# Shortening the critical path to the triangular inverse in the gated-delta scan: reordered decay, score and key work, and a new PSUM bank for the turned N

A Trainium2 kernel in raw Bass, reviewed for correctness before it was run.

## The reference

~~~python
import math
import jax, jax.numpy as jnp
from jax import lax
import numpy as np
D_MODEL = 1024
BATCH = 1
SEQ = 1024
DEPTH = 1
CTX_LEN = 256
GRID_W = 64
CHUNK = 64
NORM_EPS = 1e-6
GDN_HEADS = 4
GDN_DK = 128
GDN_DV = 128
GDN_QKV = 3 * GDN_HEADS * GDN_DK
GLA_HEADS = 4
GLA_DK = 64
GLA_DV = 128
GLA_RANK = 16
GLA_NORMALIZER = 16.0
D_FF = 2816
SPLITS = (GDN_HEADS * GDN_DK, GDN_HEADS * GDN_DK, GDN_HEADS * GDN_DV, GDN_HEADS * GDN_DV,
          2 * GDN_HEADS, 2 * GDN_HEADS,
          GLA_HEADS * GLA_DK, GLA_HEADS * GLA_DK, GLA_HEADS * GLA_DV, GLA_HEADS * GLA_DV, 2 * GLA_RANK)
D_IN_PROJ = sum(SPLITS)
MIX_WIDTH = GDN_HEADS * GDN_DV + GLA_HEADS * GLA_DV
kernel_name = "hybrid_gdn_gla_prefix_dit"
def _rms_norm(x, gain):
    xf = x.astype(jnp.float32)
    y = xf * lax.rsqrt(jnp.mean(xf * xf, axis=-1, keepdims=True) + NORM_EPS)
    return (y * gain).astype(x.dtype)
def _modulate(h, shift, scale):
    return h * (1.0 + scale) + shift
def _heads(t, n_heads):
    b, l, cdim = t.shape
    return t.reshape(b, l, n_heads, cdim // n_heads).transpose(0, 2, 1, 3)
def _merge_heads(t):
    b, h, l, d = t.shape
    return t.transpose(0, 2, 1, 3).reshape(b, l, h * d)
def _l2norm(t):
    return t * lax.rsqrt(jnp.sum(t * t, axis=-1, keepdims=True) + 1e-6)
def _flip(t):
    return jnp.flip(t, axis=2)
def _conv1d_centred(x, w):
    l = x.shape[1]
    xp = jnp.pad(x, ((0, 0), (1, 1), (0, 0)))
    return xp[:, :l] * w[0] + xp[:, 1:l + 1] * w[1] + xp[:, 2:] * w[2]
def _conv_grid_3x3(x, w, b):
    bsz, l, cdim = x.shape
    rows = l // GRID_W
    img = x.reshape(bsz, rows, GRID_W, cdim)
    out = lax.conv_general_dilated(img, w[:, :, None, :], window_strides=(1, 1), padding="SAME",
                                   dimension_numbers=("NHWC", "HWIO", "NHWC"), feature_group_count=cdim)
    return out.reshape(bsz, l, cdim) + b
def _to_chunks(t):
    b, h, l = t.shape[:3]
    t = t.reshape(b, h, l // CHUNK, CHUNK, *t.shape[3:])
    return jnp.moveaxis(t, 2, 0)
def _from_chunks(t):
    t = jnp.moveaxis(t, 0, 2)
    b, h, n, cs, d = t.shape
    return t.reshape(b, h, n * cs, d)
def _gdn_scan(q, k, v, g, beta, s0):
    q, k, v, g, beta = map(_to_chunks, (q, k, v, g, beta))
    dv = v.shape[-1]
    gc = jnp.cumsum(g, axis=-1)
    incl = jnp.tril(jnp.ones((CHUNK, CHUNK), dtype=bool))
    strict = jnp.tril(jnp.ones((CHUNK, CHUNK), dtype=bool), -1)
    diff = gc[..., :, None] - gc[..., None, :]
    decay = jnp.where(incl, jnp.exp(jnp.where(incl, diff, 0.0)), 0.0)
    kb = k * beta[..., None]
    lower = jnp.where(strict, jnp.einsum("nbhcd,nbhsd->nbhcs", kb, k) * decay, 0.0)
    rhs = jnp.concatenate([v * beta[..., None], kb * jnp.exp(gc)[..., None]], axis=-1)
    sol = lax.linalg.triangular_solve(jnp.eye(CHUNK, dtype=lower.dtype) + lower, rhs,
                                      left_side=True, lower=True, unit_diagonal=True)
    u, w = sol[..., :dv], sol[..., dv:]
    attn = jnp.einsum("nbhcd,nbhsd->nbhcs", q, k) * decay
    def step(S, xs):
        q_c, k_c, u_c, w_c, a_c, g_c = xs
        v_new = u_c - jnp.einsum("bhcd,bhde->bhce", w_c, S)
        o = (jnp.einsum("bhcd,bhde->bhce", q_c * jnp.exp(g_c)[..., None], S)
             + jnp.einsum("bhcs,bhse->bhce", a_c, v_new))
        g_last = g_c[..., -1:]
        S = S * jnp.exp(g_last)[..., None] + jnp.einsum(
            "bhcd,bhce->bhde", k_c * jnp.exp(g_last - g_c)[..., None], v_new)
        return S, o
    s_final, o = lax.scan(step, s0, (q, k, u, w, attn, gc))
    return _from_chunks(o), s_final
def _gla_scan(q, k, v, gk, s0):
    q, k, v, gk = map(_to_chunks, (q, k, v, gk))
    gc = jnp.cumsum(gk, axis=-2)
    incl = jnp.tril(jnp.ones((CHUNK, CHUNK), dtype=bool))[:, :, None]
    def step(S, xs):
        q_c, k_c, v_c, g_c = xs
        o_inter = jnp.einsum("bhcd,bhde->bhce", q_c * jnp.exp(g_c), S)
        diff = g_c[..., :, None, :] - g_c[..., None, :, :]
        dec = jnp.where(incl, jnp.exp(jnp.where(incl, diff, 0.0)), 0.0)
        attn = jnp.einsum("bhcd,bhsd,bhcsd->bhcs", q_c, k_c, dec)
        o = o_inter + jnp.einsum("bhcs,bhse->bhce", attn, v_c)
        g_last = g_c[..., -1:, :]
        S = S * jnp.exp(g_last)[..., 0, :, None] + jnp.einsum(
            "bhcd,bhce->bhde", k_c * jnp.exp(g_last - g_c), v_c)
        return S, o
    s_final, o = lax.scan(step, s0, (q, k, v, gc))
    return _from_chunks(o), s_final
def _bidirectional(scan_fn, lat_f, lat_b, ctx_f, ctx_b, s0):
    o_cf, s_cf = scan_fn(*ctx_f, s0)
    o_cb, s_cb = scan_fn(*[_flip(t) for t in ctx_b], s0)
    o_lf, _ = scan_fn(*lat_f, s_cf)
    o_lb, _ = scan_fn(*[_flip(t) for t in lat_b], s_cb)
    return o_lf + _flip(o_lb), o_cf + _flip(o_cb)
def _gdn_prepare(q, k, v, a, b, conv_w, a_log, dt_bias):
    qkv = jax.nn.silu(_conv1d_centred(jnp.concatenate([q, k, v], axis=-1), conv_w))
    q, k, v = jnp.split(qkv, 3, axis=-1)
    q = _l2norm(_heads(q, GDN_HEADS)) * (GDN_DK ** -0.5)
    k = _l2norm(_heads(k, GDN_HEADS))
    v = _heads(v, GDN_HEADS)
    bsz, l = a.shape[:2]
    a = a.reshape(bsz, l, 2, GDN_HEADS)
    g = -jnp.exp(a_log) * jax.nn.softplus(a + dt_bias)
    beta = jax.nn.sigmoid(b.reshape(bsz, l, 2, GDN_HEADS))
    return q, k, v, g.transpose(2, 0, 3, 1), beta.transpose(2, 0, 3, 1)
def _gla_prepare(q, k, v, lr, w_gk, b_gk):
    q = _heads(q, GLA_HEADS) * (GLA_DK ** -0.5)
    k = _heads(k, GLA_HEADS)
    v = _heads(v, GLA_HEADS)
    bsz, l = lr.shape[:2]
    lr = lr.reshape(bsz, l, 2, GLA_RANK)
    gk = jax.nn.log_sigmoid(jnp.einsum("blzr,zrc->zblc", lr, w_gk) + b_gk[:, None, None, :]) / GLA_NORMALIZER
    return q, k, v, _heads(gk[0], GLA_HEADS), _heads(gk[1], GLA_HEADS)
def _hybrid_mixer(h_lat, h_ctx, w_in, gdn_conv, gdn_a_log, gdn_dt_bias, gdn_norm,
                  gla_w_gk, gla_b_gk, gla_norm, w_out, with_ctx_out):
    idx = np.cumsum(SPLITS)[:-1].tolist()
    p_lat = jnp.split((h_lat @ w_in).astype(jnp.float32), idx, axis=-1)
    p_ctx = jnp.split((h_ctx @ w_in).astype(jnp.float32), idx, axis=-1)
    bsz = h_lat.shape[0]
    ql, kl, vl, gl, bl = _gdn_prepare(p_lat[0], p_lat[1], p_lat[2], p_lat[4], p_lat[5], gdn_conv, gdn_a_log, gdn_dt_bias)
    qc, kc, vc, gcx, bc = _gdn_prepare(p_ctx[0], p_ctx[1], p_ctx[2], p_ctx[4], p_ctx[5], gdn_conv, gdn_a_log, gdn_dt_bias)
    s0_a = jnp.zeros((bsz, GDN_HEADS, GDN_DK, GDN_DV), jnp.float32)
    o_a_lat, o_a_ctx = _bidirectional(
        _gdn_scan,
        (ql, kl, vl, gl[0], bl[0]), (ql, kl, vl, gl[1], bl[1]),
        (qc, kc, vc, gcx[0], bc[0]), (qc, kc, vc, gcx[1], bc[1]), s0_a)
    lq, lk, lv, lgf, lgb = _gla_prepare(p_lat[6], p_lat[7], p_lat[8], p_lat[10], gla_w_gk, gla_b_gk)
    cq, ck, cv, cgf, cgb = _gla_prepare(p_ctx[6], p_ctx[7], p_ctx[8], p_ctx[10], gla_w_gk, gla_b_gk)
    s0_b = jnp.zeros((bsz, GLA_HEADS, GLA_DK, GLA_DV), jnp.float32)
    o_b_lat, o_b_ctx = _bidirectional(
        _gla_scan,
        (lq, lk, lv, lgf), (lq, lk, lv, lgb),
        (cq, ck, cv, cgf), (cq, ck, cv, cgb), s0_b)
    def merge(o_a, z, o_b, gate, dtype):
        y_a = _merge_heads(_rms_norm(o_a, gdn_norm)) * jax.nn.silu(z)
        y_b = _merge_heads(_rms_norm(o_b, gla_norm)) * jax.nn.silu(gate)
        return (jnp.concatenate([y_a, y_b], axis=-1).astype(w_out.dtype) @ w_out).astype(dtype)
    y_lat = merge(o_a_lat, p_lat[3], o_b_lat, p_lat[9], h_lat.dtype)
    y_ctx = merge(o_a_ctx, p_ctx[3], o_b_ctx, p_ctx[9], h_ctx.dtype) if with_ctx_out else None
    return y_lat, y_ctx
def _conv_ffn(h, w_up, conv_w, conv_b, w_down, on_grid):
    u = h @ w_up
    u = _conv_grid_3x3(u, conv_w, conv_b) if on_grid else _conv1d_centred(u, conv_w[1]) + conv_b
    a, v = jnp.split(u, 2, axis=-1)
    return (jax.nn.silu(a) * v) @ w_down
def setup_inputs(seed: int = 0) -> dict:
    key = jax.random.key(seed)
    ks = jax.random.split(key, 24)
    n = jax.random.normal
    d = D_MODEL
    dt = jnp.exp(jax.random.uniform(ks[9], (DEPTH, 2, GDN_HEADS), minval=math.log(1e-3), maxval=math.log(0.1)))
    return {
        "x": n(ks[0], (BATCH, SEQ, d), jnp.float32),
        "c": n(ks[1], (BATCH, d), jnp.float32),
        "ctx": n(ks[2], (BATCH, CTX_LEN, d), jnp.float32),
        "c_ctx": n(ks[3], (d,), jnp.float32),
        "w_mod": n(ks[4], (DEPTH, d, 6 * d), jnp.float32) * d ** -0.5,
        "b_mod": n(ks[5], (DEPTH, 6 * d), jnp.float32) * 0.01,
        "norm1": 1.0 + 0.02 * n(ks[6], (DEPTH, d), jnp.float32),
        "w_in": n(ks[7], (DEPTH, d, D_IN_PROJ), jnp.float32) * d ** -0.5,
        "gdn_conv": n(ks[8], (DEPTH, 3, GDN_QKV), jnp.float32) * 3 ** -0.5,
        "gdn_a_log": jnp.log(jax.random.uniform(ks[10], (DEPTH, 2, GDN_HEADS), minval=1.0, maxval=16.0)),
        "gdn_dt_bias": dt + jnp.log(-jnp.expm1(-dt)),
        "gdn_norm": 1.0 + 0.02 * n(ks[11], (DEPTH, GDN_DV), jnp.float32),
        "gla_w_gk": n(ks[12], (DEPTH, 2, GLA_RANK, GLA_HEADS * GLA_DK), jnp.float32) * GLA_RANK ** -0.5,
        "gla_b_gk": 0.1 * n(ks[13], (DEPTH, 2, GLA_HEADS * GLA_DK), jnp.float32),
        "gla_norm": 1.0 + 0.02 * n(ks[14], (DEPTH, GLA_DV), jnp.float32),
        "w_out": n(ks[15], (DEPTH, MIX_WIDTH, d), jnp.float32) * MIX_WIDTH ** -0.5,
        "norm2": 1.0 + 0.02 * n(ks[16], (DEPTH, d), jnp.float32),
        "w_up": n(ks[17], (DEPTH, d, 2 * D_FF), jnp.float32) * d ** -0.5,
        "ffn_conv": n(ks[18], (DEPTH, 3, 3, 2 * D_FF), jnp.float32) / 3.0,
        "ffn_conv_b": 0.01 * n(ks[19], (DEPTH, 2 * D_FF), jnp.float32),
        "w_down": n(ks[20], (DEPTH, D_FF, d), jnp.float32) * D_FF ** -0.5,
        "final_norm": 1.0 + 0.02 * n(ks[21], (d,), jnp.float32),
    }
def reference(x, c, ctx, c_ctx, w_mod, b_mod, norm1, w_in, gdn_conv, gdn_a_log, gdn_dt_bias, gdn_norm,
              gla_w_gk, gla_b_gk, gla_norm, w_out, norm2, w_up, ffn_conv, ffn_conv_b, w_down, final_norm):
    sc_lat = jax.nn.silu(c)[:, None, :]
    sc_ctx = jax.nn.silu(c_ctx)
    for i in range(DEPTH):
        last = i == DEPTH - 1
        m_lat = jnp.split(sc_lat @ w_mod[i] + b_mod[i], 6, axis=-1)
        m_ctx = jnp.split(sc_ctx @ w_mod[i] + b_mod[i], 6, axis=-1)
        h_lat = _modulate(_rms_norm(x, norm1[i]), m_lat[0], m_lat[1])
        h_ctx = _modulate(_rms_norm(ctx, norm1[i]), m_ctx[0], m_ctx[1])
        y_lat, y_ctx = _hybrid_mixer(h_lat, h_ctx, w_in[i], gdn_conv[i], gdn_a_log[i], gdn_dt_bias[i], gdn_norm[i],
                                     gla_w_gk[i], gla_b_gk[i], gla_norm[i], w_out[i], not last)
        x = x + m_lat[2] * y_lat
        h_lat = _modulate(_rms_norm(x, norm2[i]), m_lat[3], m_lat[4])
        x = x + m_lat[5] * _conv_ffn(h_lat, w_up[i], ffn_conv[i], ffn_conv_b[i], w_down[i], True)
        if not last:
            ctx = ctx + m_ctx[2] * y_ctx
            h_ctx = _modulate(_rms_norm(ctx, norm2[i]), m_ctx[3], m_ctx[4])
            ctx = ctx + m_ctx[5] * _conv_ffn(h_ctx, w_up[i], ffn_conv[i], ffn_conv_b[i], w_down[i], False)
    return _rms_norm(x, final_norm)
_drawn_inputs = setup_inputs
def setup_inputs(seed=0):
    import zlib
    import numpy as np
    out = dict(_drawn_inputs(seed))
    spreads = {}
    factors = {'b_mod': 3.04,
     'norm1': 3.637,
     'gdn_norm': 22.363,
     'gla_b_gk': 2.762,
     'gla_norm': 25.128,
     'norm2': 14.099,
     'ffn_conv_b': 31.667,
     'final_norm': 7.215}
    for name, (base, spread) in spreads.items():
        noise = np.random.default_rng([zlib.crc32(name.encode()), seed]).standard_normal(out[name].shape)
        drawn = base * np.exp(spread * noise) if base else spread * noise
        out[name] = __import__('jax').numpy.asarray(drawn.astype(out[name].dtype))
    for name, factor in factors.items():
        out[name] = (out[name] * factor).astype(out[name].dtype)
    return out
~~~

## The kernel before

This version passed the check below.

Parts that the change does not touch are left out, as marked.

~~~python
from contextlib import ExitStack
import concourse.bass as bass
from concourse import mybir
F32 = mybir.dt.float32
F32R = mybir.dt.float32r
U8 = mybir.dt.uint8
BF16 = mybir.dt.bfloat16
ACT = mybir.ActivationFunctionType
ALU = mybir.AluOpType
AX_X = mybir.AxisListType.X
P = 128
D = 1024
KT = D // P
LAT = 1024
CTX = 256
TOK = LAT + CTX
NL = LAT // P
NC = CTX // P
NT = NL + NC
H = 4
HW = H * P
GRID = 64
ROWS = LAT // GRID
FF = 2816
FT = FF // P
EPS = 1e-6
LEVELS = 7
CV = 1 + LAT + 1 + CTX + 1
CO = CV - 2
CTX_AT = LAT + 1
# ... lines 31 to 36 left out
RANK = 16
BMOD, NORM1, NORM2, CONV, NGDN, NGLA, BGK, CLAT, CCTX, NPV = 0, 48, 56, 64, 100, 101, 102, 106, 114, 122
CTILES = 3 * H
NFC = 10 * 2 * FT // 4
# ... lines 41 to 56 left out
def program(nc, x, c, ctx, c_ctx, w_mod, b_mod, norm1, w_in, gdn_conv, gdn_a_log, gdn_dt_bias, gdn_norm,
            gla_w_gk, gla_b_gk, gla_norm, w_out, norm2, w_up, ffn_conv, ffn_conv_b, w_down, final_norm, out,
            stop=99):
    BASE = 16512
# ... lines 61 to 63 left out
    with es:
        sems = []
        def sem(name):
            sems.append(nc.alloc_semaphore(name))
# ... lines 68 to 72 left out
        PS = es.enter_context(nc.psum_tensor("PS", [P, 8, 512], F32))
# ... lines 74 to 141 left out
        with nc.Block() as block:
# ... lines 143 to 156 left out
            def _(g):
                g.sem_inc(s_wmu, 4)
                g.memset(ident[:, :], 0.0).then_inc(s_pool, 1)
                g.memset(ones[:, :], 1.0).then_inc(s_pool, 1)
                g.memset(mtmp[:, :, :], 0.0).then_inc(s_pool, 1)
# ... lines 162 to 195 left out
            def _(pe):
                pe.wait_ge(s_cst, 1)
                pe.wait_ge(s_vec, 9 * 16)
                pe.transpose(PS[:, 1, 0:NPV], vrow[0:NPV, :], ident[0:NPV, 0:NPV]).then_inc(s_vt, 1)
                pe.wait_ge(s_sc, 2)
                def modmm(i, v):
# ... lines 202 to 210 left out
                for j in range(48):
                    tr = pe.transpose(PS[:, 0, 2 * j:2 * j + 2], mrow[0:2, j // 4, (j % 4) * P:(j % 4 + 1) * P], ident[0:2, 0:2])
                tr.then_inc(s_mt, 1)
                pe.wait_ge(s_fv, 5 * 16)
                for j in range(4):
                    tr = pe.transpose(PS[:, 1, P + 0:P + NFC] if j == 0 else PS[:, 2, (j - 1) * P:(j - 1) * P + NFC],
                                      frow[0:NFC, j, :], ident[0:NFC, 0:NFC])
                tr.then_inc(s_vt, 1)
                def turn(t, u):
                    pe.wait_ge(s_xn, t + 1)
                    pe.wait_ge(s_hta, t + 1)
                    pe.wait_ge(s_htv, t + 1)
                    for k in range(KT):
                        tr = pe.transpose(PS[:, 4 + 2 * u + k // 4, (k % 4) * P:(k % 4 + 1) * P],
                                          xt[:, t, k * P:(k + 1) * P], ident[:, :])
                    tr.then_inc(s_xt, 1)
                for t in range(NT):
                    turn(t, t % 2)
            @block.scalar
            def _(a):
# ... lines 231 to 242 left out
                a.wait_ge(s_xs, NT)
                a.activation(rms[:, :], ssq[:, :], ACT.Sqrt, scale=1.0 / D, bias=epsc[:, :]).then_inc(s_xr, 1)
                def evac(t, u, row, half):
                    a.wait_ge(s_xt, t + 1)
                    for k in range(4):
                        ev = a.activation(hT[:, k, at(t * P, P)], PS[:, 4 + 2 * u, k * P:(k + 1) * P], ACT.Identity,
                                          scale=gain[:, row * KT + k:row * KT + k + 1], bias=mods[:, k, half:half + 1])
                    ev.then_inc(s_hta, 1)
                a.wait_ge(s_gain, 1)
                steps(a, 0, NL, lambda t, u: evac(t, u, 0, 0))
                steps(a, NL, NC, lambda t, u: evac(t, u, 1, 1))
            @block.vector
            def _(v):
# ... lines 256 to 265 left out
                for t in range(NT):
                    v.tensor_scalar(xt[:, t, :], xt[:, t, :], rstd[:, t:t + 1], None, ALU.mult).then_inc(s_xn, 1)
                def evac(t, u, row, half):
                    v.wait_ge(s_xt, t + 1)
                    for k in range(4, KT):
                        ev = v.tensor_scalar(hT[:, k, at(t * P, P)], PS[:, 5 + 2 * u, (k - 4) * P:(k - 3) * P],
                                             gain[:, row * KT + k:row * KT + k + 1], mods[:, k, half:half + 1],
                                             ALU.mult, ALU.add)
                    ev.then_inc(s_htv, 1)
                v.sem_inc(s_mr, 2)
                def row(p, u):
# ... lines 277 to 280 left out
                v.tensor_tensor(mods[:, :, :], PS[:, 0, 0:96].rearrange("p (a b) -> p a b", b=2),
                                bc(vcol[:, BMOD:BMOD + 48], 2), ALU.add).then_inc(s_mod, 1)
                v.wait_ge(s_mod, 1)
                for row, sc_at, half, nrm in ((0, KT, 0, NORM1), (1, KT, 1, NORM1), (2, 4 * KT, 0, NORM2)):
# ... lines 285 to 326 left out
        BANK = (0, 2, 5)
        PARTS = (((0, 512), (512, 512)),) + (((0, 512), (512, 512), (1024, 256)),) * 2
# ... lines 329 to 331 left out
        with nc.Block() as block:
# ... lines 333 to 346 left out
            def _(pe):
# ... lines 348 to 361 left out
                def turn_v(h):
                    pe.wait_ge(s_sil[2], h + 1)
                    for ch in range(NT):
                        c0 = ch * P + (ch >= NL)
                        tr = pe.transpose(PS[:, 5 + ch // 4, (ch % 4) * P:(ch % 4 + 1) * P], cv[2][:, c0:c0 + P], ident[:, :])
                    tr.then_inc(s_vtt, 1)
                def head(h, last_v):
                    product(0, h)
# ... lines 370 to 388 left out
                for ch in range(NT):
                    tr = pe.transpose(PS[:, 3, ch * 48:(ch + 1) * 48], lrab[:, ch * P:(ch + 1) * P], ident[0:48, 0:48])
                tr.then_inc(s_lt, 1)
                pe.wait_ge(s_gd, 3)
                for kind, m in ((0, tri), (1, suf)):
# ... lines 394 to 398 left out
            def _(a):
                a.sem_inc(s_bank[0], 1)
                a.sem_inc(s_bank[1], 1)
                def evac(kind, h):
# ... lines 403 to 407 left out
                    if kind:
                        ev = a.activation(raw[kind][:, 2 + LAT:2 + LAT + CTX], PS[:, b + 2, 0:CTX], ACT.Copy)
                    ev.then_inc(s_raw[kind], 1)
                def silu(kind, h):
                    n = CO if kind else LAT
# ... lines 413 to 417 left out
                def root(kind, h):
# ... lines 419 to 423 left out
                    if kind:
                        ev = a.activation(crn[:, CTX_AT:CO], PS[:, b + 2, 0:CTX], ACT.Sqrt, bias=epsc[:, :])
                        ev.then_inc(s_bank[kind], 1)
                    else:
                        ev.then_inc(s_bank[kind], 1)
                def head(h, u):
                    evac(0, h)
# ... lines 431 to 439 left out
                for b, (t0, n) in enumerate(PARTS[1]):
                    ev = a.activation(lrab[:, t0:t0 + n], PS[0:48, b, 0:n], ACT.Copy)
                ev.then_inc(s_la, 1)
                a.wait_ge(s_gd, 2)
                a.activation(gtmp[:, 1, :, :], gtmp[:, 0, :, :], ACT.Abs).then_inc(s_ga, 1)
                a.activation(hbias[:, 1, :], hbias[:, 1, :], ACT.Exp).then_inc(s_ga, 1)
                a.wait_ge(s_ga, 2)
                a.activation(gtmp[:, 1, :, :], gtmp[:, 1, :, :], ACT.Exp, scale=-1.0).then_inc(s_ga, 1)
                a.wait_ge(s_ga, 3)
                a.activation(gtmp[:, 1, :, :], gtmp[:, 1, :, :], ACT.Ln, bias=1.0).then_inc(s_ga, 1)
                a.activation(beta[:, :, :], ab[:, :, 8:16], ACT.Sigmoid).then_inc(s_ga, 1)
                a.wait_ge(s_gd, 4)
                a.activation(gexp[:, :, :, :], gsum[:, :, :, :], ACT.Exp).then_inc(s_ga, 1)
            @block.vector
            def _(v):
# ... lines 455 to 461 left out
                def conv(kind, h):
                    n = CO if kind else LAT
                    v.wait_ge(s_raw[kind], h + 1)
                    v.tensor_scalar(cv[kind][:, 0:n], raw[kind][:, 1:1 + n], tap(1, kind, h), None, ALU.mult).then_inc(s_cs[kind], 1)
                    for j in (0, 2):
                        v.wait_ge(s_cs[kind], h * 3 + (1 if j == 0 else 2))
                        v.scalar_tensor_tensor(out=cv[kind][:, 0:n], in0=raw[kind][:, j:j + n], scalar=tap(j, kind, h),
                                               in1=cv[kind][:, 0:n], op0=ALU.mult, op1=ALU.add).then_inc(s_cs[kind], 1)
# ... lines 470 to 507 left out
                v.scalar_tensor_tensor(out=gtmp[:, 0, :, :], in0=gtmp[:, 0, :, :], scalar=0.0, in1=gtmp[:, 1, :, :],
                                       op0=ALU.max, op1=ALU.add).then_inc(s_pad, 1)
                v.wait_ge(s_pad, 2)
                v.scalar_tensor_tensor(out=gdec[:, :, :], in0=gtmp[:, 0, :, :], scalar=-1.0,
# ... lines 512 to 515 left out
                v.wait_ge(s_ga, 6)
                v.tensor_scalar(nbeta[:, :, :], beta[:, :, :], -1.0, None, ALU.mult).then_inc(s_pad, 1)
                v.wait_ge(s_pad, 3)
                for d in range(2):
                    v.tensor_tensor(nbe[:, d, :].rearrange("p (c h) -> p c h", h=H), nbeta[:, :, 4 * d:4 * d + 4],
                                    gexp[:, 0, d, :].rearrange("p (c h) -> p c h", h=H), ALU.mult)
        if stop == 1:
            return
        spots = [55 + 2 * i for i in range(15)] + [143 + 2 * i for i in range(16)] + [197 + 2 * i for i in range(5)]
        def pair(name):
            return [place(f"{name}{d}", [P, HW], spots.pop(0)) for d in range(2)]
        kS, gB, E, dA, dN, N, NTs, X, XT, Ys = [pair(n) for n in ("kS", "gB", "E", "dA", "dN", "N", "NTs", "X", "XT", "Ys")]
        QeT, vB, kBe, Kd, WTs, Vn, S = [pair(n) for n in ("QeT", "vB", "kBe", "Kd", "WTs", "Vn", "S")]
        og = place("og", [P, NL, HW], 176)
        def two(name):
            return [sem(f"{name}_f"), sem(f"{name}_b")]
        s_ks, s_gb, s_gc, s_kk, s_kt = two("k_staged"), two("g_spread"), two("g_rows"), two("kk_kq"), two("k_turned")
        s_dm, s_exp, s_e = two("decay_args"), two("decays"), two("exp_rows")
        s_dc, s_n, s_ntp, s_nts = two("decay_arg_step"), two("n_ready"), two("n_turned"), two("nt_copied")
        s_xi0, s_x, s_xT = two("x_identity"), two("x_ready"), two("xt_ready")
        s_y, s_ys, s_p, s_pt = two("y_product"), two("y_copied"), two("p_product"), two("pt_product")
        s_at, s_atm, s_qe, s_vb = two("at_ready"), two("at_masked"), two("q_decayed"), two("v_beta")
        s_wt, s_wts, s_vn, s_vns, s_o, s_u = two("w_product"), two("w_copied"), two("vnew_product"), two("vnew_copied"), two("o_product"), two("u_product")
        s_s, s_og, s_tick = two("state"), sem("o_zeroed"), sem("masked_copy_tick")
        NLV = LEVELS - 1
        def chunk(d, i, lat):
            if lat:
                c = i if d == 0 else i * -1 + (NL - 1)
                return c, c * P
            c = NL + (i if d == 0 else NC - 1 - i)
            return c, c * P + 1
        def scan(eng, body):
            for i in range(NC):
                body(i, i, False)
            with eng.Fori(0, NL) as i:
                body(i, i + NC, True)
        with nc.Block() as block:
            @block.tensor
            def _(pe):
                def hd(b, h):
                    return PS[:, b, h * P:(h + 1) * P]
                def hs(tile, h):
                    return tile[:, h * P:(h + 1) * P]
                def four(bank, lhs, rhs, sem_):
                    for h in range(H):
                        mm = pe.matmul(hd(bank, h), lhs(h), rhs(h), start=True, stop=True)
                    mm.then_inc(sem_, 1)
                def body(i, t, lat):
                    for d in range(2):
                        c, at_ = chunk(d, i, lat)
                        b = 4 * d
                        pe.wait_ge(s_gb[d], t + 1)
                        four(b + 2, lambda h: hs(gB[d], h), lambda h: tri[:, d, :], s_gc[d])
                        pe.wait_ge(s_ks[d], t + 1)
                        four(b, lambda h: hs(kS[d], h), lambda h: hs(kS[d], h), s_kk[d])
                        if lat:
                            four(b + 1, lambda h: hs(kS[d], h), lambda h: qT[:, h, at(at_, P)], s_kk[d])
                        for h in range(H):
                            tr = pe.transpose(hd(b + 3, h), hs(kS[d], h), ident[:, :])
                        tr.then_inc(s_kt[d], 1)
                    for d in range(2):
                        b = 4 * d
                        pe.wait_ge(s_n[d], t + 1)
                        for h in range(H):
                            tr = pe.transpose(hd(b + 3, h), hs(N[d], h), ident[:, :])
                        tr.then_inc(s_ntp[d], 1)
                    for l in range(1, LEVELS):
                        for d in range(2):
                            b = 4 * d
                            if l == 1:
                                pe.wait_ge(s_nts[d], t + 1)
                            pe.wait_ge(s_x[d], t * NLV + l)
                            four(b, lambda h: hs(NTs[d], h), lambda h: hs(X[d], h), s_y[d])
                        for d in range(2):
                            b = 4 * d
                            pe.wait_ge(s_ys[d], t * NLV + l)
                            pe.wait_ge(s_xT[d], t * LEVELS + l)
                            four(b + 2, lambda h: hs(Ys[d], h), lambda h: hs(XT[d], h), s_pt[d])
                        for d in range(2):
                            if l < NLV:
                                pe.wait_ge(s_xT[d], t * LEVELS + (l + 1))
                                for h in range(H):
                                    tr = pe.transpose(hd(4 * d + 1, h), hs(XT[d], h), ident[:, :])
                                tr.then_inc(s_p[d], 1)
                    for d in range(2):
                        pe.wait_ge(s_xT[d], (t + 1) * LEVELS)
                        four(4 * d, lambda h: hs(kBe[d], h), lambda h: hs(XT[d], h), s_wt[d])
                    for d in range(2):
                        b = 4 * d
                        pe.wait_ge(s_vb[d], t + 1)
                        pe.wait_ge(s_wts[d], t + 1)
                        pe.wait_ge(s_s[d], t + 1)
                        for h in range(H):
                            pe.matmul(hd(b + 1, h), hs(XT[d], h), hs(vB[d], h), start=True, stop=False)
                            mm = pe.matmul(hd(b + 1, h), hs(WTs[d], h), hs(S[d], h), start=False, stop=True)
                        mm.then_inc(s_vn[d], 1)
                    for d in range(2):
                        b = 4 * d
                        pe.wait_ge(s_vns[d], t + 1)
                        four(b + 3, lambda h: hs(Kd[d], h), lambda h: hs(Vn[d], h), s_u[d])
                        if lat:
                            pe.wait_ge(s_qe[d], i + 1)
                            pe.wait_ge(s_atm[d], i + 1)
                            for h in range(H):
                                pe.matmul(hd(b + 2, h), hs(QeT[d], h), hs(S[d], h), start=True, stop=False)
                                mm = pe.matmul(hd(b + 2, h), hs(dA[d], h), hs(Vn[d], h), start=False, stop=True)
                            mm.then_inc(s_o[d], 1)
                scan(pe, body)
            @block.scalar
            def _(a):
                def body(i, t, lat):
                    for d in range(2):
                        a.wait_ge(s_gc[d], t + 1)
                        a.activation(E[d][:, :], PS[:, 4 * d + 2, :], ACT.Exp).then_inc(s_e[d], 1)
                        a.wait_ge(s_dm[d], t + 1)
                        ev = a.activation(dN[d][:, :], dN[d][:, :], ACT.Exp, scale=-1.0)
                        ev.then_inc(s_exp[d], 1)
                        if lat:
                            a.activation(dA[d][:, :], dA[d][:, :], ACT.Exp).then_inc(s_exp[d], 1)
                    for d in range(2):
                        a.wait_ge(s_ntp[d], t + 1)
                        a.activation(NTs[d][:, :], PS[:, 4 * d + 3, :], ACT.Copy).then_inc(s_nts[d], 1)
                    for l in range(1, LEVELS):
                        for d in range(2):
                            a.wait_ge(s_y[d], t * NLV + l)
                            a.activation(half(Ys[d][:, :], 1 << l, d), half(PS[:, 4 * d, :], 1 << l, d), ACT.Copy).then_inc(s_ys[d], 1)
                        for d in range(2):
                            if l < NLV:
                                a.wait_ge(s_p[d], t * (NLV - 1) + l)
                                a.activation(half(X[d][:, :], 1 << l, d), half(PS[:, 4 * d + 1, :], 1 << l, d), ACT.Copy).then_inc(s_x[d], 1)
                    for d in range(2):
                        a.wait_ge(s_wt[d], t + 1)
                        a.activation(WTs[d][:, :], PS[:, 4 * d, :], ACT.Copy).then_inc(s_wts[d], 1)
                    for d in range(2):
                        a.wait_ge(s_vn[d], t + 1)
                        a.activation(Vn[d][:, :], PS[:, 4 * d + 1, :], ACT.Copy).then_inc(s_vns[d], 1)
                scan(a, body)
            @block.gpsimd
            def _(g):
                g.memset(og[:, :, :], 0.0).then_inc(s_og, 1)
                ident4 = ident[:, :].unsqueeze(1).to_broadcast([P, H, P])
                ones4 = ones[:, :].unsqueeze(1).to_broadcast([P, H, P])
                def body(i, t, lat):
                    for d in range(2):
                        c, at_ = chunk(d, i, lat)
                        g.wait_ge(s_e[d], t + 1)
                        for m in (X, XT):
                            cp = g.tensor_tensor(heads(m[d][:, :]), ident4, ones4, ALU.mult)
                        cp.then_inc(s_xi0[d], 1)
                        if lat:
                            g.tensor_tensor(heads(QeT[d][:, :]), qT[:, :, at(at_, P)], heads(E[d][:, :]), ALU.mult).then_inc(s_qe[d], 1)
                        g.tensor_tensor(heads(vB[d][:, :]), vtok[:, at(c, 1), :].rearrange("p a (h n) -> p (a h) n", h=H),
                                        beta[:, at(c, 1), 4 * d:4 * d + 4].rearrange("p a h -> p (a h)").unsqueeze(2).to_broadcast([P, H, P]),
                                        ALU.mult).then_inc(s_vb[d], 1)
                        if lat:
                            g.wait_ge(s_at[d], i + 1)
                            g.tensor_tensor(heads(dA[d][:, :]), heads(dA[d][:, :]),
                                            tri[:, d, :].unsqueeze(1).to_broadcast([P, H, P]), ALU.mult).then_inc(s_atm[d], 1)
                scan(g, body)
            @block.vector
            def _(v):
                for d in range(2):
                    v.memset(Ys[d][:, :], 0.0)
                    v.memset(S[d][:, :], 0.0).then_inc(s_s[d], 1)
                v.wait_ge(s_og, 1)
                def masked_wait(*waits):
                    for sm, n in waits:
                        v.wait_ge(sm, n)
                    v.sem_inc(s_tick, 1)
                def merge(dst, l, side, src, sem_):
                    def cols(ap):
                        return ap.rearrange("p (q b h x) -> p q b h x", q=H, h=2, x=1 << l)[:, :, :, side, :]
                    mask = half(quad[:, side, l, :], 1 << l, side).unsqueeze(1)
                    v.copy_predicated(cols(dst[:, :]), mask.to_broadcast([P, H, 64 >> l, 1 << l]), cols(src)).then_inc(sem_, 1)
                def body(i, t, lat):
                    for d in range(2):
                        c, at_ = chunk(d, i, lat)
                        v.tensor_copy(heads(gB[d][:, :]), gdec[:, at(c, 1), 4 * d:4 * d + 4].rearrange("p a h -> p (a h)").unsqueeze(2)
                                      .to_broadcast([P, H, P])).then_inc(s_gb[d], 1)
                        v.tensor_copy(heads(kS[d][:, :]), kT[:, :, at(at_, P)]).then_inc(s_ks[d], 1)
                    for d in range(2):
                        c, at_ = chunk(d, i, lat)
                        v.wait_ge(s_e[d], t + 1)
                        v.tensor_tensor(heads(dA[d][:, :]), heads(PS[:, 4 * d + 2, :]), bc(gsum[:, 0, d, at(c * H, H)], P),
                                        ALU.subtract).then_inc(s_dc[d], 1)
                        v.wait_ge(s_dc[d], t + 1)
                        mx = v.tensor_scalar(dN[d][:, :], dA[d][:, :], 0.0, None, ALU.max)
                        if lat:
                            mx = v.tensor_scalar(dA[d][:, :], dA[d][:, :], 0.0, None, ALU.min)
                        mx.then_inc(s_dm[d], 1)
                    for d in range(2):
                        c, at_ = chunk(d, i, lat)
                        v.wait_ge(s_kt[d], t + 1)
                        v.tensor_tensor(heads(kBe[d][:, :]), heads(PS[:, 4 * d + 3, :]), bc(nbe[:, d, at(c * H, H)], P), ALU.mult)
                        v.tensor_tensor(heads(Kd[d][:, :]), heads(PS[:, 4 * d + 3, :]), bc(gexp[:, 1, d, at(c * H, H)], P), ALU.mult)
                        v.wait_ge(s_exp[d], (2 * t - NC + 2) if lat else t + 1)
                        for h in range(H):
                            n = v.scalar_tensor_tensor(out=N[d][:, h * P:(h + 1) * P], in0=PS[:, 4 * d, h * P:(h + 1) * P],
                                                       scalar=nbeta[:, at(c, 1), 4 * d + h:4 * d + h + 1].rearrange("p a h -> p (a h)"),
                                                       in1=dN[d][:, h * P:(h + 1) * P], op0=ALU.mult, op1=ALU.mult)
                        n.then_inc(s_n[d], 1)
                        if lat:
                            v.tensor_tensor(dA[d][:, :], PS[:, 4 * d + 1, :], dA[d][:, :], ALU.mult).then_inc(s_at[d], 1)
                    for d in range(2):
                        masked_wait((s_xi0[d], t + 1), (s_n[d], t + 1))
                        merge(X[d], 0, d, N[d][:, :], s_x[d])
                        masked_wait((s_nts[d], t + 1))
                        merge(XT[d], 0, 1 - d, PS[:, 4 * d + 3, :], s_xT[d])
                    for l in range(1, LEVELS):
                        for d in range(2):
                            masked_wait((s_pt[d], t * NLV + l))
                            merge(XT[d], l, 1 - d, PS[:, 4 * d + 2, :], s_xT[d])
                    for d in range(2):
                        c, at_ = chunk(d, i, lat)
                        last = P - 1 if d == 0 else 0
                        v.wait_ge(s_u[d], t + 1)
                        if lat:
                            v.wait_ge(s_o[d], i + 1)
                            v.tensor_tensor(og[:, at(c, 1), :].rearrange("p a n -> p (a n)"), PS[:, 4 * d + 2, :],
                                            og[:, at(c, 1), :].rearrange("p a n -> p (a n)"), ALU.add)
                        for h in range(H):
                            st = v.scalar_tensor_tensor(out=S[d][:, h * P:(h + 1) * P], in0=S[d][:, h * P:(h + 1) * P],
                                                        scalar=E[d][:, h * P + last:h * P + last + 1],
                                                        in1=PS[:, 4 * d + 3, h * P:(h + 1) * P], op0=ALU.mult, op1=ALU.add)
                        st.then_inc(s_s[d], 1)
                        v.wait_ge(s_s[d], t + 2)
                scan(v, body)
        if stop == 2:
            return
        recycle()
        ws = [place(f"ws{i}", [P, KT, P], 55 + 4 * i) for i in range(2)]
        gz = [place(f"gz{i}", [P, TOK], 63 + 5 * i) for i in range(2)]
        ga = [place(f"ga{i}", [P, TOK], 73 + 5 * i) for i in range(2)]
        cmask = place("cmask", [P, TOK], 83, BF16)
        gq = place("gq", [P, 2, LAT], 86)
        gk = place("gk", [P, 2, TOK], 94)
        gvtok = place("gvtok", [P, NT, HW], 104)
# ... lines 753 to 763 left out
        N_G, N_V, N_QK, N_ALL = H, 2 * H, 3 * H, 4 * H
        with nc.Block() as block:
# ... lines 766 to 780 left out
            def _(pe):
                for j in range(4):
                    d, p = divmod(j, 2)
                    for b, (t0, n) in enumerate(PARTS[1]):
# ... lines 785 to 787 left out
                        pe.matmul(PS[:, 6 + m % 2, 0:n], wgk[:, d, p * P:(p + 1) * P], lrab[0:32, t0:t0 + n],
                                  start=True, stop=True).then_inc(s_zm, 1)
                def pairs(first, n, parts, after=None):
                    def two_tiles(i):
                        for u in range(2):
# ... lines 793 to 804 left out
                def turn(i, u):
                    pe.wait_ge(s_gr, i * 2 + (u + 1))
                    for ch in range(NT):
                        tr = pe.transpose(PS[:, 3 * u + ch // 4, (ch % 4) * P:(ch % 4 + 1) * P],
                                          graw[u][:, ch * P:(ch + 1) * P], ident[:, :])
                    tr.then_inc(s_gvt, 1)
                pairs(0, N_V, PARTS[0])
                pairs(N_V, H, PARTS[1], turn)
# ... lines 813 to 822 left out
            def _(a):
                a.sem_inc(s_b3[0], 1)
                a.sem_inc(s_b3[1], 1)
                def decay(j):
# ... lines 827 to 835 left out
                    a.wait_ge(s_za, 3 * j + 1)
                    a.activation(ga[j % 2][:, :], ga[j % 2][:, :], ACT.Exp, scale=-1.0).then_inc(s_za, 1)
                    a.wait_ge(s_za, 3 * j + 2)
                    a.activation(ga[j % 2][:, :], ga[j % 2][:, :], ACT.Ln, bias=1.0).then_inc(s_za, 1)
# ... lines 840 to 848 left out
                def copy_v(i, u):
                    a.wait_ge(s_m3, i + (N_V + 1))
                    a.activation(graw[u][:, 0:LAT], PS[:, 3 * u:3 * u + 2, :].rearrange("p a n -> p (a n)"), ACT.Copy)
                    a.activation(graw[u][:, LAT:TOK], PS[:, 3 * u + 2, 0:CTX], ACT.Copy).then_inc(s_gr, 1)
                steps(a, 0, H, copy_v)
                for j in range(4):
# ... lines 855 to 857 left out
                    if j < 2:
                        a.activation(gq[:, j, :], src, ACT.Copy, scale=(P // 2) ** -0.5).then_inc(s_b3[u], 1)
                    else:
                        a.activation(gk[:, j - 2, 0:LAT], src, ACT.Copy)
                        a.activation(gk[:, j - 2, LAT:TOK], PS[:, 3 * u + 2, 0:CTX], ACT.Copy).then_inc(s_b3[u], 1)
            @block.vector
            def _(v):
# ... lines 865 to 868 left out
                for j in range(4):
# ... lines 870 to 877 left out
                    v.wait_ge(s_zs, 2 * j + 2)
                    v.tensor_scalar(gP[:, d, p, :], s[:, :], 1.0 / 16, None, ALU.mult).then_inc(s_zf, 1)
                def copy_v(i, u):
                    v.wait_ge(s_gvt, i + 1)
# ... lines 882 to 892 left out
        AT = place("AT", [P, HW], 41)
# ... lines 894 to 907 left out
        ND = LEVELS + 1
# ... lines 909 to 914 left out
        with nc.Block() as block:
            @block.tensor
            def _(pe):
# ... lines 918 to 926 left out
                def body(i, t, lat):
# ... lines 928 to 930 left out
                    for d in range(2):
                        pe.wait_ge(s_kde[d], t + 1)
                        for p in range(2):
                            tr = pe.transpose(PS[:, 2 + d, p * P:(p + 1) * P], Kde[d][:, p, :], ident[:, :])
                        tr.then_inc(s_t2[d], 1)
                    if lat:
                        for d in range(2):
# ... lines 938 to 963 left out
            def _(a):
                def q_factor(d, i, t, lat):
                    c, at_ = cols(d, i, lat)
                    a.wait_ge(s_s2[d], t + 1)
                    a.activation(Eq[d][:, :, :], gP[:, d, :, at(at_, P)], ACT.Exp).then_inc(s_de[d], 1)
                def k_factor(d, t):
                    a.wait_ge(s_da[d], t + 1)
                    a.activation(Ek[d][:, :, :], Ek[d][:, :, :], ACT.Exp).then_inc(s_dk[d], 1)
                def body(i, t, lat):
                    for l in range(LEVELS):
                        if lat:
                            a.wait_ge(s_lq, i * LEVELS + (l + 1))
                            a.wait_ge(s_lk, i * LEVELS + (l + 1))
                            e = Ex[l % 2][:, :, :, :]
                            a.activation(e, e, ACT.Exp).then_inc(s_lx, 1)
                        if l == 1:
                            for d in range(2):
# ... lines 981 to 984 left out
                    for d in range(2):
                        a.wait_ge(s_t2[d], t + 1)
                        a.activation(Kdt[d][:, :, :].rearrange("p a n -> p (a n)"), PS[:, 2 + d, 0:2 * P], ACT.Copy).then_inc(s_kd2[d], 1)
                scan(a, body)
            def halves(ap, m):
# ... lines 990 to 995 left out
            def _(g):
# ... lines 997 to 999 left out
                def k_args(i, t, lat):
                    for d in range(2):
# ... lines 1002 to 1006 left out
                        g.tensor_tensor(Ek[d][:, :, :], gP[:, d, :, at(last, 1)].to_broadcast([P, 2, P]),
                                        gP[:, d, :, at(at_, P)], ALU.subtract).then_inc(s_da[d], 1)
                def decayed(i, t, lat):
                    for d in range(2):
                        c, at_ = cols(d, i, lat)
                        g.wait_ge(s_dk[d], t + 1)
                        g.sem_inc(s_tkg, 1)
                        g.tensor_tensor(Kde[d][:, :, :], gk[:, :, at(at_, P)], Ek[d][:, :, :], ALU.mult).then_inc(s_kde[d], 1)
                        if lat:
                            g.wait_ge(s_de[d], t + 1)
                            g.sem_inc(s_tkg, 1)
                            g.tensor_tensor(Qe[d][:, :, :], gq[:, :, at(at_, P)], Eq[d][:, :, :], ALU.mult).then_inc(s_qe2[d], 1)
                def body(i, t, lat):
                    if not lat:
# ... lines 1021 to 1024 left out
                    for l in range(LEVELS + 1):
                        if l < LEVELS:
                            m = 1 << (LEVELS - 1 - l)
                            nb = P // (2 * m)
                            e = halves(Ex[l % 2][:, 1, :, :], m)
                            g.wait_ge(s_lK, i * LEVELS + max(l, 1))
                            g.sem_inc(s_tkg, 1)
                            g.tensor_tensor(e[:, :, :, 0, :], borders(gf, 0, m, nb), halves(gf, m)[:, :, :, 0, :], ALU.subtract)
                            g.tensor_tensor(e[:, :, :, 1, :], borders(gb, 1, m, nb), halves(gb, m)[:, :, :, 1, :],
                                            ALU.subtract).then_inc(s_lk, 1)
                        if l >= 1:
                            g.wait_ge(s_lx, i * LEVELS + l)
                            g.wait_ge(s_lp, i * ND + max(l - 1, 1))
                            g.sem_inc(s_tkg, 1)
                            g.tensor_tensor(Kt[(l - 1) % 2][:, :, :], kk, Ex[(l - 1) % 2][:, 1, :, :], ALU.mult).then_inc(s_lK, 1)
# ... lines 1040 to 1045 left out
            def _(v):
# ... lines 1047 to 1052 left out
                v.wait_ge(s_z4, 1)
                def q_args(l, at_):
                    gf, gb = gP[:, 0, :, at(at_, P)], gP[:, 1, :, at(at_, P)]
                    m = 1 << (LEVELS - 1 - l)
# ... lines 1057 to 1061 left out
                def add_o(d, i):
# ... lines 1063 to 1067 left out
                    ad = v.tensor_tensor(o, PS[:, 4 + d, :], o, ALU.add)
                    ad.then_inc(s_og2, 1) if d else None
                for l in range(2):
                    q_args(l, 0)
                def body(i, t, lat):
                    if lat:
                        kk = gk[:, :, at(i * P, P)]
                        for n in range(ND + 2):
# ... lines 1076 to 1097 left out
                            if n >= 2:
# ... lines 1099 to 1104 left out
                                v.copy_predicated(heads(AT[:, :]), both[:, lvl, :].unsqueeze(1).to_broadcast([P, H, P]),
                                                  heads(PS[:, l % 2, :])).then_inc(s_lm, 1)
                    if lat:
                        add_o(1, i)
# ... lines 1109 to 1128 left out
        x1_dram = nc.dram_tensor("x1_spill", (LAT, D), F32, kind="Internal").ap()
# ... lines 1130 to 1151 left out
        with nc.Block() as block:
# ... lines 1153 to 1165 left out
            def _(pe):
# ... lines 1167 to 1170 left out
                def turn1(t):
                    pe.wait_ge(s_5y, t + 1)
                    for h in range(2 * H):
                        tr = pe.transpose(PS[:, h // 4, (h % 4) * P:(h % 4 + 1) * P], ysb[:, h, :], ident[:, :])
                    tr.then_inc(s_5t, 1)
                def project(t):
                    pe.wait_ge(s_5e, t + 1)
# ... lines 1178 to 1184 left out
                def turn2(t):
                    pe.wait_ge(s_5n, t + 1)
                    for k in range(KT):
                        tr = pe.transpose(PS[:, 4 + k // 4, (k % 4) * P:(k % 4 + 1) * P], xn2[:, k * P:(k + 1) * P], ident[:, :])
                    tr.then_inc(s_5u, 1)
                turn1(0)
                project(0)
# ... lines 1192 to 1306 left out
        SPLIT = FT - 4
# ... lines 1308 to 1311 left out
        HI_AT = [47 + 4 * k for k in range(4)] + [95 + 4 * (SPLIT + k) for k in range(4)]
        h2hi = [place(f"h2hi{k}", [P, LAT], HI_AT[k], F32R) for k in range(KT)]
        PR, PC = ROWS + 2, GRID + 2
# ... lines 1315 to 1328 left out
        EARLY = FT - 2
# ... lines 1330 to 1336 left out
        with nc.Block() as block:
# ... lines 1338 to 1385 left out
            TAPS = [j for j in range(9) if j != 4]
# ... lines 1387 to 1561 left out
_INS = ["x", "c", "ctx", "c_ctx", "w_mod", "b_mod", "norm1", "w_in", "gdn_conv", "gdn_a_log", "gdn_dt_bias", "gdn_norm",
        "gla_w_gk", "gla_b_gk", "gla_norm", "w_out", "norm2", "w_up", "ffn_conv", "ffn_conv_b", "w_down", "final_norm"]
def kernel(**inputs):
# ... lines 1565 to 1570 left out
    for name in _INS:
        a = _np.ascontiguousarray(inputs[name])
        arrays[f"in_{name}_dram"] = a
        args.append(nc.dram_tensor(f"in_{name}_dram", a.shape, _mybir.dt.from_np(a.dtype), kind="ExternalInput").ap())
    args.append(nc.dram_tensor("out_0_dram", (1, LAT, D), F32, kind="ExternalOutput").ap())
# ... lines 1576 to 1579 left out
~~~

## The change

The change gets each chunk to its triangular inverse sooner by moving work that the inverse does not need off that path. The transpose of `N` goes to bank `4d+2`, whose decay rows are already consumed. The turned keys can therefore stay in bank `4d+3`, and `kBe` and `Kd` are computed later, in the gaps between inverse levels. The attention decay (min, exp, score product, mask) is split from the `N` decay with its own semaphore pair `s_dmin`, and is done for both directions, the score product and mask after the level-0 merges.

~~~diff
--- before.py
+++ after.py
@@ -536,8 +536,9 @@
         s_y, s_ys, s_p, s_pt = two("y_product"), two("y_copied"), two("p_product"), two("pt_product")
         s_at, s_atm, s_qe, s_vb = two("at_ready"), two("at_masked"), two("q_decayed"), two("v_beta")
         s_wt, s_wts, s_vn, s_vns, s_o, s_u = two("w_product"), two("w_copied"), two("vnew_product"), two("vnew_copied"), two("o_product"), two("u_product")
         s_s, s_og, s_tick = two("state"), sem("o_zeroed"), sem("masked_copy_tick")
+        s_dmin = two("a_decay_args")
         NLV = LEVELS - 1
         def chunk(d, i, lat):
             if lat:
                 c = i if d == 0 else i * -1 + (NL - 1)
@@ -576,9 +577,9 @@
                     for d in range(2):
                         b = 4 * d
                         pe.wait_ge(s_n[d], t + 1)
                         for h in range(H):
-                            tr = pe.transpose(hd(b + 3, h), hs(N[d], h), ident[:, :])
+                            tr = pe.transpose(hd(b + 2, h), hs(N[d], h), ident[:, :])
                         tr.then_inc(s_ntp[d], 1)
                     for l in range(1, LEVELS):
                         for d in range(2):
                             b = 4 * d
@@ -627,15 +628,16 @@
                     for d in range(2):
                         a.wait_ge(s_gc[d], t + 1)
                         a.activation(E[d][:, :], PS[:, 4 * d + 2, :], ACT.Exp).then_inc(s_e[d], 1)
                         a.wait_ge(s_dm[d], t + 1)
-                        ev = a.activation(dN[d][:, :], dN[d][:, :], ACT.Exp, scale=-1.0)
-                        ev.then_inc(s_exp[d], 1)
-                        if lat:
+                        a.activation(dN[d][:, :], dN[d][:, :], ACT.Exp, scale=-1.0).then_inc(s_exp[d], 1)
+                    if lat:
+                        for d in range(2):
+                            a.wait_ge(s_dmin[d], i + 1)
                             a.activation(dA[d][:, :], dA[d][:, :], ACT.Exp).then_inc(s_exp[d], 1)
                     for d in range(2):
                         a.wait_ge(s_ntp[d], t + 1)
-                        a.activation(NTs[d][:, :], PS[:, 4 * d + 3, :], ACT.Copy).then_inc(s_nts[d], 1)
+                        a.activation(NTs[d][:, :], PS[:, 4 * d + 2, :], ACT.Copy).then_inc(s_nts[d], 1)
                     for l in range(1, LEVELS):
                         for d in range(2):
                             a.wait_ge(s_y[d], t * NLV + l)
                             a.activation(half(Ys[d][:, :], 1 << l, d), half(PS[:, 4 * d, :], 1 << l, d), ACT.Copy).then_inc(s_ys[d], 1)
@@ -666,9 +668,10 @@
                             g.tensor_tensor(heads(QeT[d][:, :]), qT[:, :, at(at_, P)], heads(E[d][:, :]), ALU.mult).then_inc(s_qe[d], 1)
                         g.tensor_tensor(heads(vB[d][:, :]), vtok[:, at(c, 1), :].rearrange("p a (h n) -> p (a h) n", h=H),
                                         beta[:, at(c, 1), 4 * d:4 * d + 4].rearrange("p a h -> p (a h)").unsqueeze(2).to_broadcast([P, H, P]),
                                         ALU.mult).then_inc(s_vb[d], 1)
-                        if lat:
+                    if lat:
+                        for d in range(2):
                             g.wait_ge(s_at[d], i + 1)
                             g.tensor_tensor(heads(dA[d][:, :]), heads(dA[d][:, :]),
                                             tri[:, d, :].unsqueeze(1).to_broadcast([P, H, P]), ALU.mult).then_inc(s_atm[d], 1)
                 scan(g, body)
@@ -698,34 +701,42 @@
                         v.wait_ge(s_e[d], t + 1)
                         v.tensor_tensor(heads(dA[d][:, :]), heads(PS[:, 4 * d + 2, :]), bc(gsum[:, 0, d, at(c * H, H)], P),
                                         ALU.subtract).then_inc(s_dc[d], 1)
                         v.wait_ge(s_dc[d], t + 1)
-                        mx = v.tensor_scalar(dN[d][:, :], dA[d][:, :], 0.0, None, ALU.max)
-                        if lat:
-                            mx = v.tensor_scalar(dA[d][:, :], dA[d][:, :], 0.0, None, ALU.min)
-                        mx.then_inc(s_dm[d], 1)
+                        v.tensor_scalar(dN[d][:, :], dA[d][:, :], 0.0, None, ALU.max).then_inc(s_dm[d], 1)
+                    if lat:
+                        for d in range(2):
+                            v.wait_ge(s_dm[d], t + 1)
+                            v.tensor_scalar(dA[d][:, :], dA[d][:, :], 0.0, None, ALU.min).then_inc(s_dmin[d], 1)
                     for d in range(2):
                         c, at_ = chunk(d, i, lat)
-                        v.wait_ge(s_kt[d], t + 1)
-                        v.tensor_tensor(heads(kBe[d][:, :]), heads(PS[:, 4 * d + 3, :]), bc(nbe[:, d, at(c * H, H)], P), ALU.mult)
-                        v.tensor_tensor(heads(Kd[d][:, :]), heads(PS[:, 4 * d + 3, :]), bc(gexp[:, 1, d, at(c * H, H)], P), ALU.mult)
-                        v.wait_ge(s_exp[d], (2 * t - NC + 2) if lat else t + 1)
+                        v.wait_ge(s_kk[d], (2 * t - NC + 1) if lat else t + 1)
+                        v.wait_ge(s_exp[d], (2 * t - NC + 1) if lat else t + 1)
                         for h in range(H):
                             n = v.scalar_tensor_tensor(out=N[d][:, h * P:(h + 1) * P], in0=PS[:, 4 * d, h * P:(h + 1) * P],
                                                        scalar=nbeta[:, at(c, 1), 4 * d + h:4 * d + h + 1].rearrange("p a h -> p (a h)"),
                                                        in1=dN[d][:, h * P:(h + 1) * P], op0=ALU.mult, op1=ALU.mult)
                         n.then_inc(s_n[d], 1)
-                        if lat:
-                            v.tensor_tensor(dA[d][:, :], PS[:, 4 * d + 1, :], dA[d][:, :], ALU.mult).then_inc(s_at[d], 1)
                     for d in range(2):
                         masked_wait((s_xi0[d], t + 1), (s_n[d], t + 1))
                         merge(X[d], 0, d, N[d][:, :], s_x[d])
                         masked_wait((s_nts[d], t + 1))
-                        merge(XT[d], 0, 1 - d, PS[:, 4 * d + 3, :], s_xT[d])
+                        merge(XT[d], 0, 1 - d, PS[:, 4 * d + 2, :], s_xT[d])
+                    if lat:
+                        for d in range(2):
+                            v.wait_ge(s_kk[d], 2 * t - NC + 2)
+                            v.wait_ge(s_exp[d], 2 * t - NC + 2)
+                            v.tensor_tensor(dA[d][:, :], PS[:, 4 * d + 1, :], dA[d][:, :], ALU.mult).then_inc(s_at[d], 1)
                     for l in range(1, LEVELS):
                         for d in range(2):
                             masked_wait((s_pt[d], t * NLV + l))
                             merge(XT[d], l, 1 - d, PS[:, 4 * d + 2, :], s_xT[d])
+                        if l <= 2:
+                            d = l - 1
+                            c, at_ = chunk(d, i, lat)
+                            v.wait_ge(s_kt[d], t + 1)
+                            v.tensor_tensor(heads(kBe[d][:, :]), heads(PS[:, 4 * d + 3, :]), bc(nbe[:, d, at(c * H, H)], P), ALU.mult)
+                            v.tensor_tensor(heads(Kd[d][:, :]), heads(PS[:, 4 * d + 3, :]), bc(gexp[:, 1, d, at(c * H, H)], P), ALU.mult)
                     for d in range(2):
                         c, at_ = chunk(d, i, lat)
                         last = P - 1 if d == 0 else 0
                         v.wait_ge(s_u[d], t + 1)
~~~

## The check

The check is the build for the chip, then a run in the instruction-level simulator with its race detector on. The run must end, and the outputs must be finite and agree with the reference within bounds. The ways it can end:

A. it passes
B. a data race: two accesses to the same memory (SBUF, PSUM or DRAM) that nothing orders, a PSUM bank conflict among them
C. a semaphore race: a wait that different increments can meet, or an increment or clear that is not ordered with a wait and can change what the wait sees
D. deadlock or hang: instructions wait on each other for ever, whether the build finds the cycle, the simulator stops, or the run times out
E. NaN or inf turns up in an output or on the way
F. wrong values: finite, but they differ from the reference by more than the check allows
G. a read of memory that was never written or still holds another tile's data, or an access out of bounds
H. the build refuses the kernel: no space, an operand or instruction that the hardware rules do not allow, or a check of the builder such as low-precision accumulation
I. the chip stops the program with an error

## The review, before the run

Notation: b = 4d, and t runs over 2 context trips (`NC`) and then 8 latent trips.

**Bank b+2, the riskiest place.** It now holds decay rows, then N^T, then the level products, then the output.
- The decay rows are read by ScalarE (`E`, `s_e`) and VectorE (the subtract, `s_dc`). VectorE waits for both before it computes `N`. PE's `pe.wait_ge(s_n[d], t + 1)` therefore puts the transpose after both reads.
- N^T is read by ScalarE (`NTs`, `s_nts`) and then by the level-0 `merge(XT...)`, which first waits for `s_nts`, so the two readers do not collide in the bank.
- PE overwrites the bank at l=1 only after `s_nts` and `s_xT >= t*LEVELS + 1`. Both readers were redirected to `4 * d + 2`.
- The next trip's row product waits for `s_gb`, which VectorE raises after its last read of this bank.

**Bank b+3.** The turned keys now stay until l=1 (d=0) or l=2 (d=1). The next write is the `Kd`/`Vn` product, reached only after `s_xT >= (t+1)*LEVELS`, that is, after the level-6 merge. Both reads precede that merge in VectorE order. No other engine touches the bank in between.

**Bank b+1.** The score product is now read after the level-0 merges. PE's first reuse waits for `s_xT >= t*LEVELS + 2`, raised by the l=1 merge, which follows both score multiplies on VectorE.

**Bank b.** `N` now waits for `s_kk` directly instead of `s_kt`. The reuse by the `Y` product waits for `s_x`, which follows `N`.

**Counts.** `s_kk` and `s_exp` rise by 1 per context trip and by 2 per latent trip, so they stand at 2t−2 when latent trip t begins. The waits 2t−NC+1 and 2t−NC+2 select the first and second increment. At t=2 these are 3 and 4 against a standing value of 2, so no stale count satisfies them. Each semaphore is raised by one engine in order. Running ahead of a wait is already normal here: VectorE raises `s_xn` for every tile while PE waits for `t + 1`. `s_dmin` rises once per latent trip against `i + 1`. `s_dm` rises once per trip against `t + 1`.

**dA.** The chain is subtract, max (read), min, ScalarE exp, score multiply, GpSimd mask, PE. It is linked by `s_dc`, `s_dm`, `s_dmin`, the second `s_exp`, `s_at` and `s_atm`. The next trip's subtract follows VectorE's wait for `s_o`, so PE has finished reading. `dN` is read by `N` after the first `s_exp`.

**kBe and Kd.** They carry no increment, but later `s_xT` increments on the same engine cover them; the earlier version relied on `s_n` in the same way. Old readers are finished, because VectorE waited for `s_u` at the end of the previous trip.

**Deadlock.** `s_at` now comes after level 0, which needs `s_xi0[1]`. With GpSimd's old order, waiting for `s_at[0]` before building `X[1]` would have closed a cycle. The mask loop was split out, so both identities are written first. ScalarE waits for `s_dmin` before `NTs`, but VectorE does both mins before either `N`. `s_kt` was raised long before l=1.

**GpSimd early writes.** `X[1]`, `XT[1]`, `QeT[1]` and `vB[1]` may now start before `s_at[0]`. They remain gated by `s_e[1]`, which follows PE's row product and so all of PE's reads in the previous trip.

**Accumulation and operands.** Fp32 transposes already overwrote earlier matmul results in b+1. The vector operations still take one PSUM input each. Values and signs are unchanged.

**Build.** There are two more semaphores and two more register expressions of forms already used. Reusing `d` inside the level loop is harmless, because every later loop rebinds it. The semaphore allocator is not shown, which leaves a small doubt.

The place that deserves the least trust is b+2 around the N^T transpose, and its orderings close.

A 91%, B 3%, C 1%, D 2%, E 0.5%, F 1%, G 0.5%, H 1%, I 0%.

Forecast: A

## The result

The version passed the check.

## Which parts matter

Each of these was run through the same check:

- the change without its part at lines 580 to 633 (from `tr = pe.transpose(hd(b + 3, h), hs(N[d], h), ident[:, :])`) of the kernel before: produced NaN or inf ("NonfiniteError: PS has 230 nonfinite elements, 0.701904296875%")
- the change without its part at lines 670 to 711 (from `if lat:`) of the kernel before: deadlocked ("DeadlockException: Deadlock detected! / simulate(): machine quiescent with 28 timeline(s) still parked — deadlock: /   core 0 I-1932: parked on DeviceAcquire { device: Engine { engine: PE, component: WAIT_STAGE }, role: OTHER, parts: DeviceParts { mask: 65535, mode: 0 } }")
- the change without its part at lines 723 to 728 (from `merge(XT[d], 0, 1 - d, PS[:, 4 * d + 3, :], s_xT[d])`) of the kernel before: read memory that it had not written, or went out of bounds ("RuntimeError: Attempt to read data for sbuf tensor kBe0_1294 (id: 81) accessed memory that's potentially conflicting with /   - csq_726 (line 62, ")

## Why

The version passed. It holds because every access that was moved still has a wait between it and the next writer of the same bytes, and because each wait value picks out one particular increment. Below, b = 4d.

**Bank b+2.** Four contents follow one another in a latent trip: decay rows, the turned `N`, the level products, then the output.
- PE writes the transpose after `pe.wait_ge(s_n[d], t + 1)`. VectorE raises `s_n` only after `v.wait_ge(s_e[d], t + 1)` and its own subtract, so both readers of the decay rows are done.
- PE reaches the first level product into this bank after its waits for `s_nts` (ScalarE's copy) and for `s_x` and `s_xT` from the level-0 merges.
- The writer and its two readers had to move together.

The run without the part at lines 580 to 633 put the transpose back into b+3 while `NTs` and the level-0 merge still read b+2. It ended with "PS has 230 nonfinite elements, 0.701904296875%". That share corresponds to 32768 elements, or 128 × 256, which fits half of one bank. Feeding decay rows into a recursion whose degree roughly doubles at each level can overflow fp32. The tool does not print that path. The same run also let ScalarE exponentiate `dA` without `s_dmin`, so the two effects are not separated.

**Bank b+3.** The turned keys stay until `kBe` and `Kd` are computed at l = 1 (d = 0) and l = 2 (d = 1). PE's product from `kBe` waits for `s_xT[d] >= (t + 1) * LEVELS`, raised by the l = 6 merge, which is later on VectorE. PE's next write to the bank, from `Kd`, comes later still. The run without lines 723 to 728 never wrote `kBe`. It stopped at a read of `kBe0`, whose bytes the tool tied to the earlier `csq_726`. It shows that those writes are needed. It does not test how late they may be placed. If they were moved behind the l = 6 merge, PE's wait would no longer cover them (not run).

**The `dA` chain.** The order is subtract, max, `s_dm`, min, `s_dmin`, exp, second `s_exp`, score product, `s_at`, mask, `s_atm`, PE. `s_exp` and `s_kk` stand at 2t − 2 when a latent trip starts. At t = 2 that is 2; `N` waits for 3 and the score product for 4. A wait for 3 at the score product would name the `dN` exponential and not the one of `dA`. In this order VectorE's earlier waits for `s_nts`, which ScalarE raises after both `dA` exponentials, would still cover that read (not run).

**Deadlock.** The run without lines 670 to 711 deadlocked. In that mixture VectorE runs max and min under `s_dm` and never raises `s_dmin`. On the first latent trip, t = 2:
- ScalarE finishes the `dN` exponentials and then waits at `a.wait_ge(s_dmin[d], i + 1)`, which no instruction meets.
- VectorE waits before `N[0]` for `s_exp[0] >= 2t − NC + 2 = 4`. The standing value is 2 and the `dN` exponential makes it 3. The fourth increment lies behind ScalarE's wait.
- PE then waits for `s_n[0]`.

This follows from the code. The message as printed counts 28 parked timelines and names one, on PE.

The same part restored GpSimd's old order, which holds a second cycle. GpSimd would wait for `s_at[0]` before writing `X[1]`. VectorE raises `s_at[0]` only after the level-0 merge of `X[1]`, which waits for `s_xi0[1]`. The missing `s_dmin` already stops that run, so the GpSimd split alone was not tested.

**GpSimd's earlier writes.** `X[1]`, `XT[1]`, `QeT[1]` and `vB[1]` remain behind `g.wait_ge(s_e[d], t + 1)`. That follows this trip's row product, which on PE follows all of last trip's reads.

No run isolates a single wait value or a single moved line.

## On a chip

The pass says nothing about whether the new order is faster on a chip; no timing is shown. The Trainium skill's page "PSUM — Partial Sum Buffer" says that two engines on one bank and quadrant at the same time raise an error on hardware, even read against read. The code keeps ScalarE's `NTs` copy and VectorE's merge of the same bank apart with `masked_wait((s_nts[d], t + 1))`, but no chip run is shown.

## The review in hindsight

The forecast was right. The deciding steps were following bank b+2 through all its contents, with "Both readers were redirected to `4 * d + 2`", and counting `s_kk` and `s_exp` as "3 and 4 against a standing value of 2". The run with the transpose put back in b+3 supports the first of these, though it also removed the `s_dmin` wait on ScalarE.

The deadlock paragraph named the GpSimd cycle through `s_at[0]` and `X[1]` and saw why the mask loop had to be split out. That reasoning follows from the printed code. The run that deadlocked does not confirm it separately, because `s_dmin` was never raised there.

The review found the dependence of `kBe` on a later `s_xT` increment, which is the real cover for a write without an increment of its own. No real flaw stands out.

## What to carry to other kernels

When an intermediate moves to another PSUM bank, list the writer and every reader of the old and the new bank and check that all of them moved; the run with the writer but not its readers put back, which also dropped the `s_dmin` wait, ended in nonfinite values. When work on one engine is split or delayed, check that each new semaphore has its increments in the same version as its waits, and that each value computed later still has its write before the increment that its consumer waits for. The runs with such halves missing ended in a deadlock and in a read of bytes that still held another tile's data.
